# A change to a kernel

A Trainium2 kernel in raw Bass. Each change is traced through the code before it is run; then its result is given, and at the end why.

## The inputs

From the reference program:

~~~python
D_MODEL = 1024
BATCH = 1
SEQ = 512
DEPTH = 2
CHUNK = 64
QBLOCK = 128
EPS = 1e-6
ADA_STD = 0.2
D_FF = 4 * D_MODEL
MIX_A = D_MODEL // 2
POOL_WINDOWS = (2, 4, 8, 16)
POOL_GROUPS = len(POOL_WINDOWS)
POOL_CH = MIX_A // POOL_GROUPS
MIX_B = D_MODEL - MIX_A
SSM_GROUP = 16
SSM_GROUPS = MIX_B // SSM_GROUP
SSM_STATE = 64
DT_MIN = 1e-3
DT_MAX = 1e-1
HEAD_DIM = 64
C_HEADS = (D_MODEL // 2) // HEAD_DIM
D_HEADS = (D_MODEL // 2) // HEAD_DIM
C_W = C_HEADS * HEAD_DIM
D_W = D_HEADS * HEAD_DIM
IDX_HEADS = 8
IDX_DIM = 64
IDX_SCALE = (IDX_HEADS ** -0.5) * (IDX_DIM ** -0.5)
TOPK_MAX = 256
IN_CD_WIDTHS = (C_W, C_W, C_W, IDX_HEADS * IDX_DIM, IDX_DIM, IDX_HEADS, D_W, D_W, D_W)
IN_CD = sum(IN_CD_WIDTHS)
N_EVEN = (DEPTH + 1) // 2
N_ODD = DEPTH // 2
kernel_name = "hybrid_pool_s5_dsa_stickbreak_trunk"
_drawn_inputs = setup_inputs
def setup_inputs(seed: int = 0) -> dict:
    key = jax.random.key(seed)
    ks = jax.random.split(key, 26)
    f32 = jnp.float32
    nrm = lambda k, shape, s: jax.random.normal(k, shape, f32) * s
    D = D_MODEL
    G, P, C = SSM_GROUPS, SSM_STATE, SSM_GROUP
    return {
        "x": nrm(ks[0], (BATCH, SEQ, D), 1.0),
        "c": nrm(ks[1], (BATCH, D), 1.0),
        "norm_g": 1.0 + nrm(ks[2], (DEPTH, 2, D), 0.1),
        "ada_w": nrm(ks[3], (DEPTH, 2, D, 3 * D), ADA_STD * D ** -0.5),
        "ada_b": nrm(ks[4], (DEPTH, 2, 3 * D), 0.01),
        "mlp_w1": nrm(ks[5], (DEPTH, D, D_FF), D ** -0.5),
        "mlp_w2": nrm(ks[6], (DEPTH, D_FF, D), D_FF ** -0.5),
        "ab_w_in": nrm(ks[7], (N_EVEN, D, MIX_A + MIX_B), D ** -0.5),
        "ab_w_out": nrm(ks[8], (N_EVEN, MIX_A + MIX_B, D), (MIX_A + MIX_B) ** -0.5),
        "pool_w": nrm(ks[9], (N_EVEN, POOL_GROUPS, POOL_CH, POOL_CH), POOL_CH ** -0.5),
        "pool_scale": 1.0 + nrm(ks[10], (N_EVEN, MIX_A), 0.1),
        "ssm_lam_re": -0.5 + nrm(ks[11], (N_EVEN, G, P), 0.01),
        "ssm_lam_im": jnp.pi * jnp.arange(P, dtype=f32) + nrm(ks[12], (N_EVEN, G, P), 0.01),
        "ssm_log_dt": jax.random.uniform(ks[13], (N_EVEN, G), f32, math.log(DT_MIN), math.log(DT_MAX)),
        "ssm_b_re": nrm(ks[14], (N_EVEN, G, P, C), (2 * C) ** -0.5),
        "ssm_b_im": nrm(ks[15], (N_EVEN, G, P, C), (2 * C) ** -0.5),
        "ssm_c_re": nrm(ks[16], (N_EVEN, G, C, P), (2 * P) ** -0.5),
        "ssm_c_im": nrm(ks[17], (N_EVEN, G, C, P), (2 * P) ** -0.5),
        "ssm_d": nrm(ks[18], (N_EVEN, MIX_B), 1.0),
        "glu_w": nrm(ks[19], (N_EVEN, MIX_B, MIX_B), MIX_B ** -0.5),
        "glu_b": nrm(ks[20], (N_EVEN, MIX_B), 0.01),
        "cd_w_in": nrm(ks[21], (N_ODD, D, IN_CD), D ** -0.5),
        "cd_w_out": nrm(ks[22], (N_ODD, C_W + D_W, D), (C_W + D_W) ** -0.5),
        "final_g": 1.0 + nrm(ks[23], (D,), 0.1),
    }
def setup_inputs(seed=0):
    import zlib
    import numpy as np
    out = dict(_drawn_inputs(seed))
    spreads = {}
    factors = {'ssm_lam_re': 64.0,
     'ssm_b_re': 3.076,
     'ssm_b_im': 3.373,
     'ssm_c_re': 3.248,
     'ssm_c_im': 3.056,
     'glu_b': 25.979}
    for name, (base, spread) in spreads.items():
        noise = np.random.default_rng([zlib.crc32(name.encode()), seed]).standard_normal(out[name].shape)
        drawn = base * np.exp(spread * noise) if base else spread * noise
        out[name] = __import__('jax').numpy.asarray(drawn.astype(out[name].dtype))
    for name, factor in factors.items():
        out[name] = (out[name] * factor).astype(out[name].dtype)
    return out
~~~

## The kernel

This version passes the check below. Parts that the changes do not touch are left out, as marked.

~~~python
import math
import concourse.bass as bass
from concourse import mybir
ALU = mybir.AluOpType
ACT = mybir.ActivationFunctionType
F32 = mybir.dt.float32
F32R = mybir.dt.float32r
I32 = mybir.dt.int32
AX_X = mybir.AxisListType.X
P = 128
D = 1024
L = 512
KC = D // P
NB = L // P
FF = 4 * D
SQ = KC - 1
SLOT = 256
QUARTERS = 4
QT = FF // QUARTERS // P
EPS = 1e-6
CHUNK = 64
HALF = D // 2
G, S, C = 32, 64, 16
RUN = P // C
NRUN = L // RUN
GT = G // 2
WINDOWS = (2, 4, 8, 16)
PAD = 16
BAND = P + PAD
H, HD = 8, 64
TOPK = 128
IDX_SCALE = (8 ** -0.5) * (64 ** -0.5)
SLOPES = [2.0 ** (-8.0 * (h + 1) / H) for h in range(H)]
UNSEEN = -1.0e30
TAKEN = -3.0e38
FAR = 1.0e30
ADA_Q = 3 * D // 4
ADA_RING = 3
ADA_FIRST = 8
def trunk(nc, x, c, norm_g, ada_w, ada_b, mlp_w1, mlp_w2, ab_w_in, ab_w_out, pool_w, pool_scale,
# ... lines 41 to 43 left out
    def place(name, shape, dt=F32, offset=None):
        size = 4 * math.prod(shape[1:])
        if offset is None:
            offset = cursor[0]
            cursor[0] += (size + 31) // 32 * 32
        return nc.alloc_sbuf_tensor_at(name, shape, dt, offset=offset)
# ... lines 50 to 80 left out
    def lay(at, name, shape, dt=F32):
        t = place(name, shape, dt, offset=at[0])
        at[0] += (4 * math.prod(shape[1:]) + 31) // 32 * 32
        return t
# ... lines 85 to 127 left out
    ua = lay(at, "ua", [P, 4, L])
    v_tok = place("v_tok", [P, NB, HALF], F32, offset=f_at)
    g_tmp = place("g_tmp", [P, GT // 2, RUN + 1, C], F32, offset=at[0])
    ada_acc_b = place("ada_acc_b", [P, ADA_Q], F32, offset=at[0])
# ... lines 132 to 135 left out
    def band(g):
        return work[g // 2][:, g % 2 * (BAND + PAD):g % 2 * (BAND + PAD) + BAND]
    def first_band(g):
        return work[g // 2][:, g % 2 * (BAND + PAD) + BAND:(g % 2 + 1) * (BAND + PAD)]
# ... lines 140 to 157 left out
    def decay(half):
        return work[2 + half][:, 0:GT // 2 * NRUN]
# ... lines 160 to 188 left out
    def probs(step, i):
        if step % 2:
            return probs_b[:, p_at[i]:p_at[i] + (i + 1) * P]
        return work[i][:, 0:(i + 1) * P]
    def score_bank(step, n):
        return bank[(6 if step == 0 else 2) + n % 2]
# ... lines 195 to 198 left out
    psum = nc.alloc_psum_tensor("psum", [P, 8 * L], F32)
    bank = [psum[:, i * L:(i + 1) * L] for i in range(8)]
    u_dram = nc.dram_tensor("u_scratch", (HALF, L), F32, kind="Internal").ap()
    y_dram = nc.dram_tensor("y_scratch", (HALF, L), F32, kind="Internal").ap()
    def sem(name):
        return nc.alloc_semaphore(name)
    def cols(w, c0, n=SLOT):
        return w.rearrange("(k p) n -> p k n", p=P)[:, :, c0:c0 + n]
    slots = []
    AB_IN = len(slots)
    slots += [cols(ab_w_in[0], c0) for c0 in (HALF, HALF + SLOT, 0, SLOT)]
    GLU = len(slots)
    slots += [glu_w[0].rearrange("(k p) n -> p k n", p=P)]
    AB_OUT = len(slots)
    slots += [cols(ab_w_out[0], c0) for c0 in range(0, D, SLOT)]
    MLP = [len(slots)]
    slots += [None] * (8 * QUARTERS)
    CD_IN = len(slots)
    CD = dict(qc=0, kc=512, vc=1024, qi=1536, ki=2048, wi=2112, qd=2120, kd=2632, vd=3144)
# ... lines 218 to 220 left out
        for half in range(1 if name == "ki" else 2):
            cd_slots.append((name, half))
            slots.append(None if name == "ki" else cols(cd_w_in[0], CD[name] + half * SLOT))
    KI = CD_IN + cd_slots.index(("ki", 0))
    CD_OUT = len(slots)
# ... lines 226 to 228 left out
    NSLOT = len(slots)
    INDEX = [(i, h) for i in range(1, NB) for h in range(8)]
    INDEX_GROUP = 4
    index_first = CD_IN + cd_slots.index(("qd", 0))
    def index_group(n, r):
        at_ = 2 * (n - index_first) + r
        if at_ < 0:
            return range(0)
        return range(min(at_ * INDEX_GROUP, len(INDEX)), min((at_ + 1) * INDEX_GROUP, len(INDEX)))
# ... lines 238 to 275 left out
    ada_used = sem("ada_used")
    ada_used_pe = sem("ada_used_pe")
    ada_sum = sem("ada_sum")
    mods_part = sem("mods_part")
    mods_ready = sem("mods_ready")
    small_in = sem("small_in")
# ... lines 282 to 317 left out
    bands = sem("bands")
    v_ps = sem("v_ps")
    v_copied = sem("v_copied")
    c_wide_zero = sem("c_wide_zero")
    c_wide_ready = sem("c_wide_ready")
# ... lines 323 to 378 left out
    def w1_src(layer, q, i):
        return mlp_w1[layer].rearrange("(k p) n -> p k n", p=P)[
            :, :, bass.ds(q * (FF // QUARTERS) + i * SLOT, SLOT)]
    def w2_src(layer, q, i):
        v = mlp_w2[layer].rearrange("(k p) n -> p k n", p=P)
        return v[:, bass.ds(q * QT, QT), i * SLOT:(i + 1) * SLOT]
    ADA_STEPS = 8 * 4
    ADA_EARLY = 8 * 2
    ADA_UNITS = {2: (0, 2 * D, HALF), 3: (0, 2 * D + HALF, HALF)}
    for u in range(4):
        ADA_UNITS[4 + u] = (1, u * ADA_Q, ADA_Q)
    def ada_src(a, qt, k):
        return ada_w[a // 2, a % 2, k * P:(k + 1) * P, bass.ds(qt * ADA_Q, ADA_Q)]
    def y_rows(half, i):
        return y_dram.rearrange("(g c) t -> c g t", c=C)[
            :, half * GT:(half + 1) * GT, i * NRUN:(i + 1) * NRUN]
# ... lines 395 to 398 left out
        def rows(v):
            return v.rearrange("(r c) -> r c", c=P)
# ... lines 401 to 405 left out
        def load(n, src, q=None):
            if n >= 2:
                sp.wait_ge(lo_ready, n - 1 + (0 if q is None else 8 * q))
            dst = raw[n % 2][:, :, :]
            if n == GLU:
                dst = dst.rearrange("p a b -> p (a b)").rearrange("p (k n) -> p k n", k=4)
            sp.dma_start(dst, src).then_inc(raw_in[n % 2], 16)
        def load_first(e):
            if e >= ADA_FIRST:
                sp.wait_ge(ada_used_pe, e - ADA_FIRST + 1)
            part = D if e < 8 else 0
            sp.dma_start(ada_first[:, e % ADA_FIRST, :], ada_w[0, 0, e % 8 * P:(e % 8 + 1) * P, part:part + D])\
              .then_inc(ada_in0[e % ADA_FIRST], 16)
        ada_next = [0]
        def more_ada(count):
            for _ in range(count):
                n = ada_next[0]
                a, c0, w = ADA_UNITS[2 + n // 8]
                if n >= ADA_RING:
                    sp.wait_ge(ada_used, n - ADA_RING + 1)
                sp.dma_start(ada_ring[:, n % ADA_RING, 0:w], ada_w[0, a, n % 8 * P:(n % 8 + 1) * P, c0:c0 + w])\
                  .then_inc(ada_in[n % ADA_RING], 16)
                ada_next[0] += 1
# ... lines 429 to 459 left out
        def quarter(layer, q):
            n0 = MLP[layer]
            for i in range(8):
                load(n0 + i, w1_src(layer, q, i) if i < 4 else w2_src(layer, q, i - 4), q)
                if layer == 0:
                    for e in (2 * i, 2 * i + 1):
                        sp.wait_ge(ada_used, 2 * ADA_STEPS - ADA_EARLY - 16 + e + 1 + 16 * q)
                        sp.dma_start(ada_l1_ring[:, e, :], ada_src(2 + e // 8, q, e % 8))\
                          .then_inc(ada_l1[i], 16)
# ... lines 469 to 479 left out
        for half in range(2):
# ... lines 481 to 487 left out
        def own(ins):
            pool_n[0] += 1
            ins.then_inc(pool_own, 1)
        def settle():
            pool.wait_ge(pool_own, pool_n[0])
# ... lines 493 to 528 left out
        def square_tile(k, wait):
            wait()
            if squares[0]:
                pool.wait_ge(sumsq_ready, squares[0])
            if k == 0:
                ins = pool.tensor_tensor(sumsq[:, :], xT[:, k, :], xT[:, k, :], ALU.mult)
            else:
                own(pool.tensor_tensor(work[3][:, 0:L], xT[:, k, :], xT[:, k, :], ALU.mult))
                settle()
                ins = pool.tensor_tensor(sumsq[:, :], sumsq[:, :], work[3][:, 0:L], ALU.add)
            ins.then_inc(sumsq_ready, 1)
            squares[0] += 1
        for half in range(2):
# ... lines 542 to 552 left out
        def mlp(layer):
            t0 = first_tile[MLP[layer] + 8 * (QUARTERS - 1) + 4]
            for k in range(SQ):
                square_tile(k, lambda: pool.wait_ge(dve_drain, drains[t0 + k][1]))
# ... lines 557 to 565 left out
        def keep_causal(buf, j, signal):
            v = buf[:, z_at[j]:z_at[j] + P]
            ins = pool.affine_select(out=v, in_=v, compare_op=ALU.is_gt, fill=0.0, base=0,
                                     pattern=[[1, P]], channel_multiplier=-1)
            ins.then_inc(signal, 1)
# ... lines 571 to 584 left out
    def _(act):
        def own(ins):
            act_n[0] += 1
            ins.then_inc(act_own, 1)
        def settle():
            act.wait_ge(act_own, act_n[0])
        def rows(v):
            return v.rearrange("(r c) -> r c", c=P)
# ... lines 593 to 600 left out
        def prep(n, q=None):
            m, over = n, 0
            if q is not None:
                over = q
            act.wait_ge(raw_in[n % 2], landed[n] + 64 * over)
            if n >= 2:
                act.wait_ge(tile_done, first_tile[n - 1] + 16 * over)
            w = HD + 8 if n == KI else SLOT
            act.activation(w_hi[n % 2][:, :, 0:w], raw[n % 2][:, :, 0:w], ACT.Copy).then_inc(hi_ready, 1)
        act.wait_ge(params, 1)
        act.activation(sm[:, 0, :], pb[:, 56:72], ACT.Exp).then_inc(setup_act, 1)
# ... lines 612 to 616 left out
        for k in range(KC):
            act.wait_ge(xT_ps, k + 1)
            act.activation(xT[:, k, :], bank[k % 4], ACT.Copy).then_inc(xT_out, 1)
        x_sums = small[:, 52:56]
        for b in range(NB):
# ... lines 622 to 631 left out
        def ada_rows_out(u):
            act.wait_ge(ada_used_pe, 8 * u + 8)
            own(act.activation(first_acc[u][:, 0:HALF], bank[4], ACT.Copy))
            act.activation(first_acc[u][:, HALF:], bank[5], ACT.Copy).then_inc(ada_row, 1)
            settle()
        def f_out(i):
            act.wait_ge(mats_ps, i + 1)
            dst = (e_re, e_im)[i // 4][:, (i % 4) * 4:(i % 4) * 4 + 4, :]
            act.activation(dst.rearrange("p t n -> p (t n)"), bank[2 + i % 2], ACT.Copy).then_inc(mats_out, 1)
        def token_rms(a, last_tile):
            act.preload_act_table(ACT.Sqrt)
            act.wait_ge(dve_drain, drains[last_tile][1])
            act.activation(work[2][:, 0:L], xT[:, KC - 1, :], ACT.Square).then_inc(last_square, 1)
            act.wait_ge(norm_sum, a)
            act.activation(rms_col, bank[5][:, 0:NB], ACT.Sqrt, scale=1.0 / D, bias=eps_t[:, 0:1])\
               .then_inc(norm_rms, 1)
        def modulate(a):
            act.wait_ge(mods_ready, a + 1)
            for k in range(KC):
                if a == 0 and k == 4:
                    prep(1)
                act.wait_ge(xn_ready, 8 * a + k + 1)
                act.activation(h_hi[:, k, :], work[k % 4][:, 0:L], ACT.Identity, bias=mods[:, a, k:k + 1])\
                   .then_inc(hh_ready, 1)
        ada_rows_out(0)
        f_out(0)
        f_out(1)
        act.wait_ge(params_ps, 2)
        for ri in range(2):
            for g2 in range(2):
                part = slice(S * g2, S * g2 + S)
                own(act.activation(cb[ri][part, :, :],
                                   bank[ri].rearrange("p (t g c) -> p g t c", g=2, c=C)[part, g2], ACT.Copy))
        settle()
        act.sem_inc(c_ready, 1)
        f_out(2)
        f_out(3)
        ada_rows_out(1)
        prep(0)
        f_out(4)
        f_out(5)
        modulate(0)
        f_out(6)
        f_out(7)
        def copy_tile(t, dst, src=None, **kw):
            act.wait_ge(tile_done, t + 1)
            act.activation(dst, bank[t % 4] if src is None else src, ACT.Copy, **kw).then_inc(act_drain, 1)
        def u_by_runs():
            act.wait_ge(u_out, 16 * 4)
            act.wait_ge(bd_ready, 1)
            act.wait_ge(turns, 1)
            for m in range(0, RUN, 2):
                j = RUN - 1 - m
                act.dma_start(u_run[m * C:(m + 1) * C, :, :],
                              u_dram.rearrange("(g c) t -> c g t", c=C)[:, :, j * NRUN:(j + 1) * NRUN])\
                   .then_inc(u_in, 16)
        for n in (AB_IN, AB_IN + 1):
            for r in range(2):
                t = first_tile[n] + r
                ct = 2 * (n - AB_IN) + r
                copy_tile(t, ub[:, ct, :, :], bank[t % 4].rearrange("p (k j) -> p j k", j=RUN))
                act.wait_ge(act_drain, drains[t][1])
                act.dma_start(u_dram[ct * P:(ct + 1) * P, :],
                              ub[:, ct, :, :].rearrange("p j k -> p (j k)")).then_inc(u_out, 16)
            prep(n + 2)
        u_by_runs()
        for half in range(2):
            mag = sm[:, 5, half * GT // 2:(half + 1) * GT // 2].unsqueeze(2)
            d_ = decay(half).rearrange("p (t k) -> p t k", k=NRUN)
            own(act.activation(d_, mag.to_broadcast([P, GT // 2, NRUN]), ACT.Copy))
            settle()
            act.activation(d_[:, :, 0:1], mag, ACT.Copy, scale=0.0).then_inc(decay_ready, 1)
        own(act.activation(rot_c[:, :, :], rot_s[:, :, :], ACT.Sin, scale=3.1415925))
        settle()
        own(act.activation(rot_c[:, :, :], rot_c[:, :, :], ACT.Square))
        own(act.activation(rot_s[:, :, :], rot_s[:, :, :], ACT.Sin, scale=6.283185))
        settle()
        act.sem_inc(rot_sin, 1)
        for r in range(2):
            copy_tile(first_tile[AB_IN + 2] + r, ua[:, r, :])
        prep(GLU)
        for i in range(8, 12):
            act.wait_ge(mats_ps, i + 1)
            t = (i - 8) * 4
            act.activation(kr[:, t:t + 4, :].rearrange("p t n -> p (t n)"), bank[i % 2][0:2 * C, :],
                           ACT.Copy).then_inc(mats_out, 1)
        act.wait_ge(mats_out, 12)
        act.wait_ge(toep_zero, 1)
        for m in range(0, RUN, 2):
            for g2 in range(2):
                act.dma_start(
                    toep[m * C:(m + 1) * C, :, :].rearrange("c (t g) n -> c g t n", g=2)[
                        :, g2, :, (RUN - 1 - m) * C:],
                    kr[g2 * C:(g2 + 1) * C, :, 0:(m + 1) * C]).then_inc(toep_in, 16)
        for r in range(2):
            copy_tile(first_tile[AB_IN + 3] + r, ua[:, 2 + r, :])
        prep(AB_OUT)
        act.preload_act_table(ACT.Gelu_apprx_tanh)
        for half in range(2):
            for b in (2 * half, 2 * half + 1):
                act.wait_ge(y_ps, b + 1)
                act.activation(y_run[:, half * GT + b % 2:(half + 1) * GT:2, :],
                               bank[b].rearrange("p (g k) -> p g k", k=NRUN), ACT.Gelu_apprx_tanh)\
                   .then_inc(y_copied, 1)
            act.wait_ge(y_copied, 2 * half + 2)
            for i in range(0, RUN, 2):
                act.dma_start(y_rows(half, i), y_run[i * C:(i + 1) * C, half * GT:(half + 1) * GT, :])\
                   .then_inc(y_out_s[half], 16)
        for b in range(NB):
            act.wait_ge(v_ps, NB)
            act.activation(v_tok[:, b, :], bank[4 + b], ACT.Copy).then_inc(v_copied, 1)
        act.wait_ge(states, 2)
        for ct in range(4):
            act.wait_ge(y_in[ct // 2], 16 * 2)
            act.activation(yg_hi[:, ct, :], y_t[:, ct, :], ACT.Copy).then_inc(gelu_hi, 1)
            if ct == 1:
                act.preload_act_table(ACT.Sigmoid)
                for g in range(4):
                    act.wait_ge(pool_ps, g + 1)
                    act.activation(h_hi[:, g, :], bank[4 + g], ACT.Identity, scale=pb[:, 16 + g:17 + g])\
                       .then_inc(cat_hi, 1)
        for m in range(4):
            t = first_tile[GLU] + m
            act.wait_ge(tile_done, t + 1)
            act.activation(gate_t[:, m, :], bank[t % 4], ACT.Sigmoid, bias=pb[:, 20 + m:21 + m])\
               .then_inc(act_drain, 1)
        for m in range(4):
            act.wait_ge(cat_mid, m + 1)
            act.activation(h_hi[:, 4 + m, :], cat_f[:, m, :], ACT.Copy).then_inc(cat_hi, 1)
        for n in range(AB_OUT, MLP[0]):
            prep(n + 1)
        token_rms(1, first_tile[MLP[0]] - 1)
        modulate(1)
        def quarter(layer, q, last=False):
            n0, t0 = MLP[layer], first_tile[MLP[layer]]
            a0 = 32 * layer
            for i in range(8):
                if not (last and i == 7):
                    prep(n0 + i + 1, q)
                if i < 4:
                    for r in range(2):
                        t = 2 * i + r
                        act.wait_ge(tile_done, t0 + t + 1 + 16 * q)
                        if t >= 2:
                            act.wait_ge(a_ready, a0 + t - 1 + 8 * q)
                        act.activation(work[t % 2][:, 0:L], bank[(t0 + t) % 4], ACT.Relu)\
                           .then_inc(act_drain, 1)
                        act.wait_ge(act_drain, drains[t0 + t][1] + 8 * q)
                        act.activation(a_hi[:, t, :], work[t % 2][:, 0:L], ACT.Square)\
                           .then_inc(square_done, 1)
        with act.Fori(0, QUARTERS) as q:
            quarter(0, q)
        token_rms(2, first_tile[CD_IN] - 1)
        modulate(2)
        def index_relu(group):
            for cnt in group:
                i, h = INDEX[cnt]
                act.wait_ge(idx_ps, cnt + 1)
                if cnt >= 2:
                    act.wait_ge(idx_acc, cnt - 1)
                act.activation(work[cnt % 2][:, 0:(i + 1) * P], bank[4 + cnt % 4][:, 0:(i + 1) * P],
                               ACT.Relu).then_inc(idx_rel, 1)
        def out_hi(pair):
            for tile, b, signal in ((pair, 7, oc_ps), (4 + pair, 6, o_ps)):
                act.wait_ge(signal, 2 * pair + 2)
                act.activation(h_hi[:, tile, :], bank[b], ACT.Copy).then_inc(cat_hi, 1)
        def z_copies(step, blocks):
            z = z_sb[step % 3]
            if step >= 3:
                act.wait_ge(o_ps, step - 2)
            for j in blocks:
                act.wait_ge(z_ps, NB * step + j + 1)
                act.activation(z[:, z_at[j]:z_at[j] + (NB - j) * P], score_bank(step, j)[:, 0:(NB - j) * P],
                               ACT.Copy).then_inc(z_copied, 1)
        def prob_exps(step, order):
            for n in order:
                i = NB - 1 - n
                act.wait_ge(max_ready, NB * step + n + 1)
                act.activation(probs(step, i), probs(step, i), ACT.Exp, bias=small[:, i:i + 1],
                               accum_out=small[:, 8 + i:9 + i]).then_inc(p_exp, 1)
        def soft_logs(step):
            s_ = sp_sb[step % 2]
            act.wait_ge(z_abs, step + 1)
            own(act.activation(s_[:, :], s_[:, :], ACT.Exp, scale=-1.0))
            settle()
            act.activation(s_[:, :], s_[:, :], ACT.Ln, bias=eps_t[:, 1:2]).then_inc(z_soft, 1)
        for j, (name, half) in enumerate(cd_slots):
            n = CD_IN + j
            prep(n + 1)
            t0 = first_tile[n]
            if n == CD_OUT - 1:
                act.preload_act_table_set("natural_log_exp_and_others")
            if name == "ki":
                copy_tile(t0, ki_t[0:HD, :], bank[t0 % 4][0:HD, :])
                own(act.activation(ki_t[HD:, :], bank[t0 % 4][0:HD, :], ACT.Copy))
                settle()
                copy_tile(t0 + 1, wi_row[HD:HD + 8, :], bank[t0 % 4][HD:HD + 8, :], scale=IDX_SCALE)
            elif name in ("vd", "vc"):
                for b in range(NB):
                    copy_tile(t0 + b, qk[name][:, b, half * SLOT:(half + 1) * SLOT],
                              bank[(t0 + b) % 4][:, 0:SLOT])
# ... lines 833 to 837 left out
            else:
                dst = qi_t if name == "qi" else qk[name]
                for r in range(2):
                    copy_tile(t0 + r, dst[:, 2 * half + r, :], scale=HD ** -0.5 if name in ("qd", "qc") else 1.0)
                    if n == index_first and r == 0:
                        act.wait_ge(wi_ps, 1)
                        act.activation(wi_t[:, :, :].rearrange("p b h -> p (b h)"), bank[7][:, 0:NB * 8],
                                       ACT.Copy).then_inc(wi_ready, 1)
                    index_relu(index_group(n, r))
        soft_logs(0)
        for step in range(1, H + 1):
            if step < H:
                z_copies(step, range(2 if step == 1 else NB))
            for n in range(NB):
# ... lines 852 to 855 left out
                act.activation(pT[:, 0:i + 1, i * P:(i + 1) * P],
                               bank[n % 2][:, 0:(i + 1) * P].rearrange("p (j q) -> p j q", q=P),
                               ACT.Copy).then_inc(t_copied, 1)
            if step == 1:
                z_copies(step, range(2, NB))
# ... lines 861 to 886 left out
        for half in range(2):
            for b in range(0, NB, 2):
                act.wait_ge(fin_ps, NB * half + b + 1)
                act.activation(y_out[:, b, half * HALF:(half + 1) * HALF], bank[NB * (1 - half) + b], ACT.Copy,
                               scale=out_rms[:, b:b + 1]).then_inc(fin_act, 1)
    @block.vector
    def _(dve):
        def own(ins):
            dve_n[0] += 1
            ins.then_inc(dve_own, 1)
        def settle():
            dve.wait_ge(dve_own, dve_n[0])
        def tt(o, a, b, op):
            own(dve.tensor_tensor(o, a, b, op))
            settle()
        def ts(o, a, s1, s2, op0, op1=ALU.bypass):
            own(dve.tensor_scalar(o, a, s1, s2, op0, op1))
            settle()
        def stt(o, a, s1, b, op0, op1):
            own(dve.scalar_tensor_tensor(out=o, in0=a, scalar=s1, in1=b, op0=op0, op1=op1))
            settle()
# ... lines 908 to 921 left out
        def ada_steps(count):
            for _ in range(count):
                ada_step()
# ... lines 925 to 944 left out
        DT, LRDT, TH, RED, MAG, MAG8, SIN, SINH, COS, AR, AI, DEN, RD, X1, X2, ZR, ZI, K_, CU, SU, \
            PH, RS = (0, 1, 2, 3, 4, 5, 6, 7, 8, 9, 10, 11, 12, 13, 14, 15, 16, 17, 18, 19, 20, 21)
        def v(i):
            return sm[:, i, :]
        lr, li = pb[:, 24:40], pb[:, 40:56]
        M, A, SB = ALU.mult, ALU.add, ALU.subtract
# ... lines 951 to 1006 left out
        def token_rstd(a):
            dve.wait_ge(norm_rms, a + 1)
            own(dve.reciprocal(rms_col, rms_col))
            settle()
            for b in range(NB):
                dve.tensor_scalar(rstd[:, b * P:(b + 1) * P], ident[:, :], rms_col[:, b:b + 1], None, M)\
                   .then_inc(norm_diag, 1)
        def first_scales():
            dve.wait_ge(ada_sum, 1)
            own(dve.tensor_tensor(mods[:, 0, 8:16], bank[7][:, 0:8], pa[:, 40:48], A))
            settle()
            dve.scalar_tensor_tensor(out=mods[:, 0, 8:16], in0=mods[:, 0, 8:16], scalar=1.0,
                                     in1=pa[:, 0:8], op0=A, op1=M).then_inc(first_scale, 1)
        def first_shifts():
            dve.wait_ge(ada_sum, 2)
            dve.tensor_tensor(mods[:, 0, 0:8], bank[5][:, 0:8], pa[:, 32:40], A).then_inc(mods_ready, 1)
            dve.wait_ge(mods_ready, 1)
            dve.wait_ge(first_scale, 1)
            dve.sem_inc(mods_part, 2)
        def ada_collect(u):
            a, c0, w = ADA_UNITS[u]
            c0, w = c0 // P, w // P
            dve.wait_ge(ada_sum, u + 1)
            dve.tensor_tensor(mods[:, a, c0:c0 + w], bank[7][:, 0:w],
                              pa[:, 32 + a * 24 + c0:32 + a * 24 + c0 + w], A).then_inc(mods_part, 1)
        def ada_scale(a, parts):
            dve.wait_ge(mods_part, parts)
            dve.scalar_tensor_tensor(out=mods[:, a, 8:16], in0=mods[:, a, 8:16], scalar=1.0,
                                     in1=pa[:, a * 8:a * 8 + 8], op0=A, op1=M).then_inc(mods_ready, 1)
            dve.wait_ge(mods_ready, a + 1)
        def ada_gate(a, parts):
            dve.wait_ge(mods_part, parts)
            own(dve.tensor_scalar(mods[:, a, 16:24], mods[:, a, 16:24], 1.0, None, A))
            settle()
# ... lines 1041 to 1051 left out
        def fb(b):
            return b[:, :, :].unsqueeze(2).to_broadcast([P, GT, RUN, C])
        def fp(p):
            return p[:, :, 0:RUN].unsqueeze(3).to_broadcast([P, GT, RUN, C])
# ... lines 1056 to 1066 left out
        def prep(n, q=None):
            dve.wait_ge(hi_ready, n + 1 + (0 if q is None else 8 * q))
            w = HD + 8 if n == KI else SLOT
            dve.tensor_tensor(w_lo[n % 2][:, :, 0:w], raw[n % 2][:, :, 0:w],
                              w_hi[n % 2][:, :, 0:w].bitcast(F32), SB).then_inc(lo_ready, 1)
        prep(0)
        def scaled(a, k):
            dve.scalar_tensor_tensor(out=work[k % 4][:, 0:L], in0=xT[:, k, :], scalar=mods[:, a, 8 + k:9 + k],
                                     in1=bank[6], op0=M, op1=M).then_inc(xn_ready, 1)
        def modulate(a):
            dve.wait_ge(rstd_ready, a + 1)
            scaled(a, 0)
            for k in range(KC):
                if k + 1 < KC:
                    scaled(a, k + 1)
                dve.wait_ge(hh_ready, 8 * a + k + 1)
                dve.scalar_tensor_tensor(out=h_lo[:, k, :], in0=work[k % 4][:, 0:L], scalar=mods[:, a, k:k + 1],
                                         in1=h_hi[:, k, :].bitcast(F32), op0=A, op1=SB).then_inc(h_ready, 1)
# ... lines 1085 to 1103 left out
        def by_channel(c_t, n=0, w=GT):
            return c_t[:, n:n + w, :].unsqueeze(2).to_broadcast([P, w, RUN + 1, C])
        def by_power(p_t, n=0, w=GT):
            return p_t[:, n:n + w, :].unsqueeze(3).to_broadcast([P, w, RUN + 1, C])
# ... lines 1108 to 1126 left out
            def flat(t):
                return t[:, half * GT // 2:(half + 1) * GT // 2, :].rearrange("p t k -> p (t k)")
# ... lines 1129 to 1147 left out
        for half in range(2):
# ... lines 1149 to 1182 left out
        def residual(t, k, a, q=None):
            over = 0 if q is None else q
            dve.wait_ge(tile_done, t + 1 + 16 * over)
            dve.scalar_tensor_tensor(out=xT[:, k, :], in0=bank[t % 4], scalar=mods[:, a, 16 + k:17 + k],
                                     in1=xT[:, k, :], op0=M, op1=A).then_inc(dve_drain, 1)
# ... lines 1188 to 1203 left out
        def quarter(layer, q, last=False):
            n0, t0 = MLP[layer], first_tile[MLP[layer]]
            a0 = 32 * layer
            for i in range(8):
# ... lines 1208 to 1237 left out
                if layer == 0 and i % 4 == 3:
                    s = i // 4
                    dve.wait_ge(ada_sum, 8 + s + 1 + 2 * q)
                    dve.tensor_tensor(mods[:, 2 + s, bass.ds(q * 6, 6)], bank[7][:, 0:6],
                                      pa[:, bass.ds(q * 6 + 32 + (2 + s) * 24, 6)], A).then_inc(mods_part, 1)
        with dve.Fori(0, QUARTERS) as q:
            quarter(0, q)
# ... lines 1245 to 1250 left out
        def block_score(i):
            return score[:, sc_at[i]:sc_at[i] + (i + 1) * P]
# ... lines 1253 to 1271 left out
        def take_round(i):
            own(dve.max(out=top8, in_=block_score(i)))
            settle()
            own(dve.match_replace(out=block_score(i), in_to_replace=top8, in_values=block_score(i),
                                  imm_value=TAKEN))
            settle()
# ... lines 1278 to 1291 left out
        def out_lo(pair):
            for r, (tile, b) in enumerate(((pair, 7), (4 + pair, 6))):
                dve.wait_ge(cat_hi, 8 + 2 * pair + r + 1)
                dve.tensor_tensor(h_lo[:, tile, :], bank[b], h_hi[:, tile, :].bitcast(F32), SB)\
                   .then_inc(cat_ready, 1)
        def softplus_sum(head):
            dve.wait_ge(z_soft, head + 1)
            dve.scalar_tensor_tensor(out=sp_sb[head % 2][:, :], in0=z_sb[head % 3][:, :], scalar=0.0,
                                     in1=sp_sb[head % 2][:, :], op0=ALU.max, op1=A).then_inc(sp_diag, 1)
# ... lines 1301 to 1319 left out
        def score_norms(step):
            dve.wait_ge(p_exp, NB * (step + 1))
            own(dve.reciprocal(small[:, 12:12 + NB], small[:, 8:8 + NB]))
            settle()
            for n in range(NB):
                i = NB - 1 - n
                dve.tensor_scalar(probs(step, i), probs(step, i), small[:, 12 + i:13 + i], None, M)\
                   .then_inc(p_ready, 1)
        for j, (name, half) in enumerate(cd_slots):
# ... lines 1329 to 1373 left out
        for half in range(2):
# ... lines 1375 to 1379 left out
    def _(pe):
        def mm(o, lhsT, rhs, start, stop, **kw):
            return nc.tensor.matmul(o, lhsT, rhs, start=start, stop=stop, **kw)
        def transpose(o, in_):
            n = in_.shape[0]
            return nc.tensor.transpose(o, in_, ident[0:n, 0:n])
        def product(o, w, x_, first, last):
            (w_h, w_l), (x_h, x_l) = w, x_
            mm(o, w_h, x_h, first, False)
            mm(o, w_h, x_l, False, False)
            return mm(o, w_l, x_h, False, last)
# ... lines 1391 to 1404 left out
        def ada_pair(e):
            for r in range(2):
                pe.wait_ge(ada_in0[(e + r) % ADA_FIRST], 16 * ((e + r) // ADA_FIRST + 1))
            for turn in range(2):
                for r in range(2):
                    part = (turn + r) % 2
                    last = mm(bank[4 + part][S * r:S * r + S, :], c_wide[:, (e + r) % 8, :],
                              ada_first[:, (e + r) % ADA_FIRST, part * HALF:(part + 1) * HALF],
                              e % 8 == 0, e % 8 == 6, skip_group_check=True)
                    if turn:
                        last.then_inc(ada_used_pe, 1)
        def ada_columns(u):
            pe.wait_ge(ada_row, u + 1)
            for j in range(KC):
                last = mm(bank[7 - 2 * u][:, j:j + 1], first_acc[u][:, j * P:(j + 1) * P], ones[:, 0:1],
                          True, True)
            last.then_inc(ada_sum, 1)
        pe.wait_ge(x_in, 16)
        for k in range(KC):
# ... lines 1424 to 1427 left out
            last.then_inc(xT_ps, 1)
        def ada_sums(value, unit, q=None):
            pe.wait_ge(mods_part, unit)
            pe.wait_ge(ada_used, value - ADA_EARLY)
            acc = ada_acc_b if q is None and unit % 2 else ada_acc
            for j in range(6 if q is not None else ADA_UNITS[unit][2] // P):
                last = mm(bank[7][:, j:j + 1], acc[:, j * P:(j + 1) * P], ones[:, 0:1], True, True)
            last.then_inc(ada_sum, 1)
        def idle_products(count):
            for _ in range(count):
                mm(bank[4][:, 0:P], ident[:, :], ident[:, :], True, True)
        def norm(a):
            def token_sums(squares, first):
                for b in range(NB):
                    last_ = mm(bank[5][:, b:b + 1], squares[:, b * P:(b + 1) * P], ones[:, 0:1],
                               first and b == 0, not first and b == NB - 1, skip_group_check=True)
                return last_
# ... lines 1445 to 1451 left out
        def spread(a):
            for b in range(NB):
                pe.wait_ge(norm_diag, NB * a + b + 1)
                last_ = mm(bank[6][:, b * P:(b + 1) * P], ones[:, :], rstd[:, b * P:(b + 1) * P],
                           b == 0, b == NB - 1, skip_group_check=True)
            last_.then_inc(rstd_ready, 1)
        def f_transposes(i):
            if i >= 2:
                pe.wait_ge(mats_out, i - 1)
            f = (f_re, f_im)[i // 4]
            for r in range(4):
                t = (i % 4) * 4 + r
                last = transpose(bank[2 + i % 2][:, r * P:(r + 1) * P],
                                 f[:, t, :, :].rearrange("p m c -> p (m c)"))
            last.then_inc(mats_ps, 1)
        pe.wait_ge(c_wide_ready, 1)
        pe.wait_ge(params, 1)
        pe.wait_ge(xT_out, KC)
        for e in range(0, 8, 2):
            ada_pair(e)
        ada_columns(0)
        ada_pair(8)
        pe.wait_ge(f_ready, 1)
        f_transposes(0)
        f_transposes(1)
        ada_pair(10)
        pe.wait_ge(cn_in, 16 * 4)
        for ri in range(2):
            for b in range(4):
                last = transpose(bank[ri][:, b * P:(b + 1) * P],
                                 c_nat[ri][:, b, :, :].rearrange("p w s -> p (w s)"))
        last.then_inc(params_ps, 1)
        ada_pair(12)
        f_transposes(2)
        f_transposes(3)
        spread(0)
        ada_pair(14)
        ada_columns(1)
        pe.wait_ge(f_ready, 2)
        f_transposes(4)
        f_transposes(5)
        def slot_ready(n, q=None):
            pe.wait_ge(lo_ready, n + 1 + (0 if q is None else 8 * q))
        def tile_free(t, q=None):
            if t >= 4:
                by_dve, count = drains[t - 4]
                pe.wait_ge(dve_drain if by_dve else act_drain, count + (0 if q is None else 8 * q))
        def weight(n, k, c0, w=P):
            return w_hi[n % 2][:, k, c0:c0 + w], w_lo[n % 2][:, k, c0:c0 + w]
        def h(k, c0=0, w=L):
            return h_hi[:, k, c0:c0 + w], h_lo[:, k, c0:c0 + w]
        def tile(n, t, r, q=None, moving=h):
            tile_free(t, q)
            for k in range(8):
                last = product(bank[t % 4], weight(n, k, r * P), moving(k), k == 0, k == 7)
            last.then_inc(tile_done, 1)
        def first_tiles(n, t, ready, value, q=None, moving=h):
            for r in range(2):
                tile_free(t + r, q)
            for k in range(8):
                pe.wait_ge(ready, value(k))
                for r in range(2):
                    last = product(bank[(t + r) % 4], weight(n, k, r * P), moving(k), k == 0, k == 7)
                    if k == 7:
                        last.then_inc(tile_done, 1)
        def plain_slots(n0, count, ready, base):
            for n in range(n0, n0 + count):
                slot_ready(n)
                if n == n0:
                    first_tiles(n, first_tile[n], ready, lambda k: base + k + 1)
                else:
                    for r in range(2):
                        tile(n, first_tile[n] + r, r)
        def injections():
            pe.wait_ge(u_in, 16 * RUN)
            pe.wait_ge(mods_part, 2)
            for g in range(G):
                t, p0 = g // 2, S * (g % 2)
                for e_, b0 in ((e_re, 4), (e_im, 6)):
                    o = bank[b0 + t // 8][p0:p0 + S, (t % 8) * NRUN:(t % 8 + 1) * NRUN]
                    last = mm(o, e_[:, t, p0:p0 + S], u_run[:, g, :], True, True)
            last.then_inc(inj_ps, 1)
        slot_ready(AB_IN)
        pe.wait_ge(c_ready, 1)
        first_tiles(AB_IN, first_tile[AB_IN], h_ready, lambda k: k + 1)
        f_transposes(6)
        f_transposes(7)
        for n in (AB_IN + 1, AB_IN + 2):
            slot_ready(n)
            if n == AB_IN + 1:
                pe.wait_ge(mats_out, 8)
            for r in range(2):
                tile(n, first_tile[n] + r, r)
        injections()
        pe.wait_ge(g_ready, 1)
        pe.wait_ge(skip_ready, 1)
        pe.wait_ge(act_drain, drains[first_tile[AB_IN + 3] - 1][1])
        for i in range(8, 12):
            if i >= 10:
                pe.wait_ge(mats_out, i - 1)
            for r in range(4):
                t = (i - 8) * 4 + r
                o = bank[i % 2][0:2 * C, r * P:(r + 1) * P]
                for n_, (b_, g_) in enumerate(((bd[0], g_re), (bd[1], g_ni))):
                    mm(o, b_[:, t, :], g_[:, t, 0:RUN, :].rearrange("p m c -> p (m c)"), n_ == 0 and r == 0, False,
                       skip_group_check=True)
            t = (i - 8) * 4
            mm(bank[i % 2][0:2 * C, :].rearrange("p (t n) -> p t n", n=P)[:, :, 0:C], ident[0:2 * C, 0:2 * C],
               skip_d[:, t:t + 4, :], False, True, skip_group_check=True).then_inc(mats_ps, 1)
        slot_ready(AB_IN + 3)
        for r in range(2):
            tile(AB_IN + 3, first_tile[AB_IN + 3] + r, r)
        pe.wait_ge(toep_in, 16 * 2 * RUN)
        def y_at(g):
            t = g // 2
            return bank[2 * (t // 8) + g % 2][:, (t % 8) * NRUN:(t % 8 + 1) * NRUN]
        def toep_outputs(half):
            for g in range(half * GT, (half + 1) * GT):
                mm(y_at(g), toep[:, g, :], u_run[:, g, :], g % GT < 2, False, skip_group_check=True)
        def state_outputs(t):
            for g_, b_ in ((g_re, s_t1), (g_ni, s_t2)):
                for g2 in range(2):
                    part = slice(S * g2, S * g2 + S)
                    last_ = mm(y_at(2 * t + g2)[:, 1:], g_[part, t, 1:, :].rearrange("p m c -> p (m c)"),
                               b_[part, t, 0:NRUN - 1], False, t % 8 == 7 and g_ is g_ni, skip_group_check=True)
                    if t % 8 == 7 and g_ is g_ni:
                        last_.then_inc(y_ps, 1)
        def half_outputs(half):
            toep_outputs(half)
            pe.wait_ge(states, half + 1)
            for t in range(half * GT // 2, (half + 1) * GT // 2):
                state_outputs(t)
        half_outputs(0)
        pe.wait_ge(act_drain, drains[first_tile[GLU] - 1][1])
        half_outputs(1)
        pe.wait_ge(inj_read, 2)
        ada_sums(8 * 3, 2)
        pe.wait_ge(poolw_in, 16)
        pe.wait_ge(mods_part, 3)
        for b in range(NB):
            for g in range(4):
                last = mm(bank[4 + b][:, g * P:(g + 1) * P], ua[:, g, b * P:(b + 1) * P], pool_w_t[:, g, :],
                          g == 0, g == 3, skip_group_check=True)
            last.then_inc(v_ps, 1)
        pe.wait_ge(bands, 1)
        pe.wait_ge(v_copied, NB)
        for g in range(4):
            d_cols = slice(g * P, (g + 1) * P)
            o = bank[4 + g]
            mm(o[:, 0:PAD], v_tok[:, 0, d_cols], first_band(g), True, False, skip_group_check=True)
            mm(o[:, PAD:BAND], v_tok[:, 0, d_cols], band(g)[:, PAD:], False, False, skip_group_check=True)
            for b in range(1, NB):
                w = min(BAND, L - b * P)
                last = mm(o[:, b * P:b * P + w], v_tok[:, b, d_cols], band(g)[:, 0:w], False, b == NB - 1,
                          skip_group_check=True)
            last.then_inc(pool_ps, 1)
        pe.wait_ge(cat_ready, 4)
        ada_sums(8 * 4, 3)
        slot_ready(GLU)
        pe.wait_ge(y_copied, 4)
        glu_h = w_hi[GLU % 2][:, :, :].rearrange("p a b -> p (a b)").rearrange("p (k n) -> p k n", k=4)
        glu_l = w_lo[GLU % 2][:, :, :].rearrange("p a b -> p (a b)").rearrange("p (k n) -> p k n", k=4)
        t = first_tile[GLU]
        for m in range(4):
            tile_free(t + m)
        for k in range(4):
            pe.wait_ge(gelu_lo, k + 1)
            for m in range(4):
                last = product(bank[(t + m) % 4],
                               (glu_h[:, k, m * P:(m + 1) * P], glu_l[:, k, m * P:(m + 1) * P]),
                               (yg_hi[:, k, :], yg_lo[:, k, :]), k == 0, k == 3)
                if k == 3:
                    last.then_inc(tile_done, 1)
        pe.wait_ge(cat_ready, 4)
        ada_sums(8 * 5, 4)
        for i in range(4):
            n = AB_OUT + i
            slot_ready(n)
            if i == 0:
                first_tiles(n, first_tile[n], cat_ready, lambda k: k + 1)
            else:
                for r in range(2):
                    tile(n, first_tile[n] + r, r)
                    if r == 0:
                        ada_sums(8 * (5 + i), 4 + i)
        norm(1)
        def a(k):
            return a_hi[:, k, :], a_lo[:, k, :]
        def quarter(layer, q):
            n0, t0 = MLP[layer], first_tile[MLP[layer]]
            a0 = 32 * layer
            for i in range(8):
                slot_ready(n0 + i, q)
                t, moving = t0 + 2 * i, h if i < 4 else a
                if i == 0:
                    first_tiles(n0, t, h_ready, lambda k: 8 * (2 * layer + 1) + k + 1, q)
                elif i == 4:
                    first_tiles(n0 + 4, t, a_ready, lambda k: a0 + k + 1 + 8 * q, q, a)
                else:
                    for r in range(2):
                        tile(n0 + i, t + r, r, q, moving)
                if layer == 0 and i % 4 == 3:
                    ada_sums(2 * ADA_STEPS + 8 * (i // 4 + 1) + 16 * q, 8 + i // 4 + 2 * q, q)
        with pe.Fori(0, QUARTERS) as q:
            quarter(0, q)
        norm(2)
        def index_products(group):
            for cnt in group:
                i, hh = INDEX[cnt]
                if cnt == 3:
                    pe.wait_ge(wi_ready, 1)
                if cnt >= 4:
                    pe.wait_ge(idx_rel, cnt - 3)
                p0 = HD * (hh % 2)
                mm(bank[4 + cnt % 4][:, 0:(i + 1) * P], qi_t[p0:p0 + HD, hh // 2, i * P:(i + 1) * P],
                   ki_t[p0:p0 + HD, 0:(i + 1) * P], True, True).then_inc(idx_ps, 1)
        def stick_cat(pair):
            return 8 + 2 * pair + 2
        qd, kd, vd, qc, kc, vc = (qk[x_] for x_ in ("qd", "kd", "vd", "qc", "kc", "vc"))
        def stick_head(step):
            return step ^ 1
        def scores(step, n):
            i, j = NB - 1 - n, n
            if step or n >= 2:
                pe.wait_ge(s_used, NB * step + n - 1)
            if step >= 2 or n >= 2:
                pe.wait_ge(z_copied, NB * step + n - 1)
            hs = stick_head(step)
            p0, p1, t = HD * (step % 2), HD * (hs % 2), step // 2
            mm(bank[4 + n % 2][:, 0:(i + 1) * P], qc[p0:p0 + HD, t, i * P:(i + 1) * P],
               kc[p0:p0 + HD, t, 0:(i + 1) * P], True, True).then_inc(s_ps, 1)
            mm(score_bank(step, n)[:, 0:(NB - j) * P], kd[p1:p1 + HD, t, j * P:(j + 1) * P],
               qd[p1:p1 + HD, t, j * P:], True, True).then_inc(z_ps, 1)
        def prob_transposes(pr):
            for n in range(NB):
                i = NB - 1 - n
                pe.wait_ge(p_ready, NB * pr + n + 1)
                if n >= 2:
                    pe.wait_ge(t_copied, NB * pr + n - 1)
                elif pr:
                    pe.wait_ge(r_used, NB * (pr - 1) + n + 3)
                for j in range(i + 1):
                    last = transpose(bank[n % 2][:, j * P:(j + 1) * P], probs(pr, i)[:, j * P:(j + 1) * P])
                last.then_inc(t_ps, 1)
# ... lines 1696 to 1727 left out
        for j, (name, half) in enumerate(cd_slots):
# ... lines 1729 to 1805 left out
        def out_sums(squares, first):
            for b in range(NB):
                o = bank[2][:, 3 * P + b:3 * P + b + 1]
                last_ = mm(o, squares[:, b * P:(b + 1) * P], ones[:, 0:1], first and b == 0,
                           not first and b == NB - 1, skip_group_check=True)
            return last_
        def scaled_transposes(half, b):
            for r in range(NB):
                k = NB * half + r
                if b == 0:
                    pe.wait_ge(dve_drain, last_residual[k][1])
                last_ = mm(bank[NB * (1 - half) + b][:, r * P:(r + 1) * P], xT[:, k, b * P:(b + 1) * P],
                           g_diag[:, k, :], r == 0, r == NB - 1, skip_group_check=True)
            last_.then_inc(fin_ps, 1)
# ... lines 1820 to 1833 left out
INPUTS = ["x", "c", "norm_g", "ada_w", "ada_b", "mlp_w1", "mlp_w2", "ab_w_in", "ab_w_out", "pool_w",
          "pool_scale", "ssm_lam_re", "ssm_lam_im", "ssm_log_dt", "ssm_b_re", "ssm_b_im", "ssm_c_re",
          "ssm_c_im", "ssm_d", "glu_w", "glu_b", "cd_w_in", "cd_w_out", "final_g"]
def kernel(**inputs):
# ... lines 1838 to 1842 left out
    for name in INPUTS:
        a = np.ascontiguousarray(inputs[name])
        arrays[f"in_{name}"] = a
        args.append(nc.dram_tensor(f"in_{name}", a.shape, mybir.dt.from_np(a.dtype),
                                   kind="ExternalInput").ap())
    out = nc.dram_tensor("out", (1, L, D), F32, kind="ExternalOutput")
# ... lines 1849 to 1852 left out
~~~

## The check

Each version is built for the chip and then run in the instruction-level simulator with its race detector on. The run must end, and the outputs must be finite and agree with the reference within bounds. A version can fail by a data race, a semaphore race, a deadlock, NaN or inf, wrong values, a read of memory that it has not written, or a refusal by the build. The simulator fills memory that was never written with NaN and refuses most reads of bytes that still belong to an earlier tile. The race detector takes semaphore waits and drains, with what follows from them, as order. Queue order serves between TensorE's matmuls and transposes, except in the row-tile case below; on another engine it does not order a compute instruction's write after an earlier compute instruction's read, whatever the distance. It also counts as data races, when nothing orders them, two engines on one PSUM bank and 32-partition quadrant, reads included; two matmuls from different row tiles of one tiling mode into one bank and quadrant; and two Pool instructions in which different Q7 cores both read or both write the same 16 partitions, the cores being counted from each operand's start partition. A wait on an engine's compute instruction covers its earlier compute instructions. Most reads of SBUF or PSUM bytes last written under another tensor's name are refused, padding included.

## Change 1, to the kernel above

~~~diff
--- before.py
+++ after.py
@@ -737,9 +737,10 @@
             for i in range(0, RUN, 2):
                 act.dma_start(y_rows(half, i), y_run[i * C:(i + 1) * C, half * GT:(half + 1) * GT, :])\
                    .then_inc(y_out_s[half], 16)
-        for b in range(NB):
-            act.wait_ge(v_ps, NB)
-            act.activation(v_tok[:, b, :], bank[4 + b], ACT.Copy).then_inc(v_copied, 1)
+            if half == 0:
+                for b in range(NB):
+                    act.wait_ge(v_ps, NB)
+                    act.activation(v_tok[:, b, :], bank[4 + b], ACT.Copy).then_inc(v_copied, 1)
         act.wait_ge(states, 2)
         for ct in range(4):
             act.wait_ge(y_in[ct // 2], 16 * 2)
@@ -1542,7 +1543,6 @@
                 pe.wait_ge(mats_out, 8)
             for r in range(2):
                 tile(n, first_tile[n] + r, r)
-        injections()
         pe.wait_ge(g_ready, 1)
         pe.wait_ge(skip_ready, 1)
         pe.wait_ge(act_drain, drains[first_tile[AB_IN + 3] - 1][1])
@@ -1558,6 +1558,7 @@
             t = (i - 8) * 4
             mm(bank[i % 2][0:2 * C, :].rearrange("p (t n) -> p t n", n=P)[:, :, 0:C], ident[0:2 * C, 0:2 * C],
                skip_d[:, t:t + 4, :], False, True, skip_group_check=True).then_inc(mats_ps, 1)
+        injections()
         slot_ready(AB_IN + 3)
         for r in range(2):
             tile(AB_IN + 3, first_tile[AB_IN + 3] + r, r)
@@ -1583,16 +1584,17 @@
                 state_outputs(t)
         half_outputs(0)
         pe.wait_ge(act_drain, drains[first_tile[GLU] - 1][1])
-        half_outputs(1)
         pe.wait_ge(inj_read, 2)
-        ada_sums(8 * 3, 2)
         pe.wait_ge(poolw_in, 16)
-        pe.wait_ge(mods_part, 3)
         for b in range(NB):
             for g in range(4):
                 last = mm(bank[4 + b][:, g * P:(g + 1) * P], ua[:, g, b * P:(b + 1) * P], pool_w_t[:, g, :],
                           g == 0, g == 3, skip_group_check=True)
             last.then_inc(v_ps, 1)
+        half_outputs(1)
+        pe.wait_ge(v_copied, NB)
+        ada_sums(8 * 3, 2)
+        pe.wait_ge(mods_part, 3)
         pe.wait_ge(bands, 1)
         pe.wait_ge(v_copied, NB)
         for g in range(4):
~~~

### Trace

1. The hunks, in order.
- ACT: the four `v_tok` copies (banks 4 to 7, `v_copied`) move from after both `y_run` halves to the end of half 0.
- PE: `injections()` (`e_re`, `e_im`, `u_run`, banks 4 to 7, `inj_ps`) leaves its place before the `g_ready` wait.
- PE: it reappears after the `kr` products (banks 0 and 1, `mats_ps` 9 to 12).
- PE: `half_outputs(1)` (banks 2 and 3) moves behind the `v` products (banks 4 to 7, `v_ps`). `ada_sums(8 * 3, 2)` and the `mods_part` 3 wait follow it, with an added `v_copied` wait.

2. Does ACT now wait in a circle? After half 0's y copies it meets `act.wait_ge(v_ps, NB)`, value 4. PE reaches the `v` products after `half_outputs(0)`, `act_drain`, `inj_read` 2 and `poolw_in` 16. Half 0 of ACT needs `y_ps` 2, given by t = 7. PE's `act_drain` value belongs to the last AB_IN tile, copied before the Gelu preload. None of these needs an ACT instruction behind the v copies. Then `half_outputs(1)` raises `y_ps` to 4, and ACT's b = 2 and b = 3 get 3 and 4. The printed circle is open.

3. Can `inj_read` 2 depend on `half_outputs(1)`? Previously that function ran first, and its `states` 2 wait already required DVE to complete the half-1 scan. That scan must consume injections without `y_ps` 4, since `state_outputs` for t = 8 to 15 waits for the scan. DVE's chain body is left out; the data flow supplies the order, so the moved wait need not block.

4. Does moving the injections create a circle through `g_ready`? PE now requires G and the `kr` products first. DVE's printed helpers for G (`by_channel`, `by_power`) precede the chain helpers and the half loop, but the lines signalling `g_ready` are left out. ACT's `kr` copies need `mats_ps` 9 to 12, now raised before injections; PE's waits for `mats_out` 9 and 10 inside i = 10 and 11 rely only on those copies. ACT issued the `u_run` DMAs before these copies, so `u_in` 16 * 8 does not depend on PE's later work (four on this queue, the others unprinted).

5. PSUM around injections. For g = 0, 15, 31, t is 0, 7, 15: real parts use banks 4, 4, 5 and imaginary parts 6, 6, 7. The `kr` products use only banks 0 and 1. Its closing K = 32 product is in bank 1, so its new neighbour does not share a bank across row tiles. `mods_part` 2 still guards the first adaptive results.

6. PSUM around V. Is bank 7 still being read by DVE when V writes it? `inj_read` 2 stays ahead of the products, and the old `mods_part` 3 guard protected the unit-2 sum, which now comes later. V writes bank 4 for b = 0, bank 6 for b = 2, bank 7 for b = 3. ACT reads only after all four signals. Meanwhile half 1 writes banks 2 and 3, disjoint from those reads.

7. The relocated sum writes four columns of bank 7. `pe.wait_ge(v_copied, NB)` covers ACT's last read; `mods_part` 3 then covers DVE's collect before the pooling products reuse bank 7. The wait for `ada_used` is 24 - 16 = 8. Unit 2 still yields `ada_sum` 3, in unchanged order. DVE could already receive it only after half 1's states, and the added `v_copied` dependency is met by step 2.

8. Inputs to V. `ua` tiles are copied by ACT under `act_drain`; the final drain wait remains before V. `poolw_in` is also retained. Its issuing line is left out. `half_outputs(1)` still waits for `states` 2 and follows the bank 2/3 drain.

9. SBUF lifetime is the exposed part. `v_tok` is 4 * 512 * 4 = 8192 bytes at `f_at`. The F transposes finish long before `y_ps`; ACT has observed that through `mats_ps` 8. Yet the write can now overlap DVE's second scan and PE's half-1 reads. Whether scan scratch shares `f_at` is in omitted placement lines, so no conflict is shown.

10. The same question exists for late reads of `e_re` and `e_im`: `kr` copying can now precede or overlap injections. Aliasing of `kr` or `toep` with those is unprinted. `u_run` remains live for both injections and Toeplitz products, so extending injections does not extend its final use.

11. ACT's operations are Copy with legal PSUM inputs and SBUF output. Copy occurs in every activation set by the Trainium skill's ScalarE page, so the Gelu table remains usable. All `v_tok` bytes are written before PE's later `v_copied` wait permits pooling.

12. No printed line gives a failure. The riskiest access is the earlier `v_tok` write, closed against PSUM by `v_ps` 4 and against F reads by `mats_ps` 8; hidden aliases remain the main uncertainty. The forecast is a pass.

Verdict before the run: it passes the check (chance of passing: 66 in 100).

### Result

The version passed the check. It also gave the right result on a Trainium2 chip.

## Why change 1 passed

A near version failed with a data race:

~~~text
PsumBankConflict: PSUM bank conflict (core 0): PE WRITE(psum) and the earlier Activation READ(psum) both use PSUM bank 7, partitions 0-31, and nothing orders them: the earlier instruction is Activation instruction #105 and engine PE is only synchronized with Activation instructions through #94.
Prior Instruction I-1176 : ACT Activation wait:S[v_ps]>=4 out=[dt.float32@v_tok_111_set+1536:[[2048, 128], [1, 512]]] in=[dt.float32@psum_set+3584:[[4096, 128], [1, 512]], 0, 1, 0] func=ActivationFunctionType.Copy  update:S[v_copied]++1
[cut]
~~~

From that version to this one:

~~~diff
--- before.py
+++ after.py
@@ -1593,4 +1593,5 @@
             last.then_inc(v_ps, 1)
         half_outputs(1)
+        pe.wait_ge(v_copied, NB)
         ada_sums(8 * 3, 2)
         pe.wait_ge(mods_part, 3)
~~~

The most exposed point is bank 7. After the move, the `v` products fill banks 4 to 7, ACT copies them out through `bank[4 + b]`, and `ada_sums(8 * 3, 2)` then overwrites columns of `bank[7]`. `half_outputs(1)` lies between, but it works in banks 2 and 3, and none of its printed waits covers ACT's `v_tok` copies.

The added `pe.wait_ge(v_copied, NB)` makes PE wait for all four copies before that sum. The near version lacked exactly this line. Its message names ACT's read `psum_set+3584`, which is 7 * 512, and the output `v_tok_111_set+1536`, which is 3 * 512: the copy with b = 3. PE was synchronized with ACT only through #94, while this read is #105. The PE instruction is not named; the first product of the moved `ada_sums` is likely.

The later `pe.wait_ge(v_copied, NB)`, after the `bands` wait, comes too late for the sum. Before the change, the sum ran ahead of the `v` products, and `pe.wait_ge(mods_part, 3)` stood between them.

The rule comes from the message and the PSUM page: two engines on one bank and 32-partition quadrant need an order. The wait closes no circle, because the copies need only `v_ps` 4, issued before `half_outputs(1)`, after ACT's half 0.

The trace in hindsight. Step 7 decided it: it names the four columns of bank 7 and the added `v_copied` wait as the cover for ACT's last read. Recounted: 24 - 16 = 8, 512 / 128 = 4 columns, 4 * 512 * 4 = 8192 bytes, and b = 3 reads bank 7. Step 12 ranked the `v_tok` write as riskiest and not the bank 7 sum, a matter of weight. Steps 3, 4, 9 and 10 leaned on left-out lines: the DVE scan, the `g_ready` signal, and what shares `f_at`, `kr` or `toep`. The pass shows no fault there in the simulator; the separate chip result was also right, though it does not reveal those placements.

To carry over. When a PSUM write is moved behind products that another engine copies out of the same bank, check that a wait that covers that engine's last copy, directly or through another engine, stands before the moved write, not only before a later reuse.
